# A change to a kernel

A Trainium2 kernel in raw Bass. Each change is traced through the code before it is run; then its result is given, and at the end why.

## The inputs

From the reference program:

~~~python
D_MODEL = 1024
BATCH = 1
SEQ = 512
DEPTH = 2
BLOCK = 128
A_HEADS = 8
A_HEAD_DIM = 64
A_WIDTH = A_HEADS * A_HEAD_DIM
DILATED = ((128, 1), (512, 4), (2048, 16))
B_WIDTH = D_MODEL - A_WIDTH
SCONV_WIDTH = 3
IN_SPLITS = (A_WIDTH, A_WIDTH, A_WIDTH, B_WIDTH, B_WIDTH, B_WIDTH)
IN_WIDTH = sum(IN_SPLITS)
RET_HEADS = 4
RET_KDIM = D_MODEL // RET_HEADS
RET_VDIM = 2 * D_MODEL // RET_HEADS
RET_CHUNK = 128
ROPE_BASE = 10000.0
D_FF = 2816
FFN_CONV_WIDTH = 3
EPS = 1e-6
N_EVEN = (DEPTH + 1) // 2
N_ODD = DEPTH // 2
HEAD_DIM = 64
NSA_HEADS = 8
NSA_KV_HEADS = 2
NSA_GROUP = NSA_HEADS // NSA_KV_HEADS
SB_HEADS = 8
CMP_BLOCK = 32
CMP_STRIDE = 16
SLC_BLOCK = 64
SLC_TOPK = 16
WINDOW = 512
WIN_QBLOCK = 128
SLC_QCHUNK = 64
SB_QBLOCK = 128
CONV_WIDTH = 3
ROPE_THETA = 10000.0
RMS_EPS = 1e-6
NEG_INF = -1e30
FORCE_BONUS = 1e4
NSA_WIDTH = NSA_HEADS * HEAD_DIM
KV_WIDTH = NSA_KV_HEADS * HEAD_DIM
SB_WIDTH = SB_HEADS * HEAD_DIM
IN_WIDTH_2 = sum(IN_SPLITS_2)
def setup_inputs(seed=0):
    out = dict(first_inputs(seed))
    for name, value in second_inputs(seed + 1).items():
        if name != "x":
            out[name + "_2"] = value
    return out
def setup_inputs(seed=0):
    import zlib
    import numpy as np
    out = dict(_drawn_inputs(seed))
    spreads = {}
    factors = {'even_q_gain': 8.0,
     'even_k_gain': 8.0,
     'ret_gn_gain': 5.057,
     'g_pre_mix_2': 2.805,
     'ck_pe_2': 8.0,
     'ck_b1_2': 26.536,
     'cv_pe_2': 8.0,
     'cv_b1_2': 35.29,
     'g_post_mix_2': 3.507,
     'g_pre_ffn_2': 3.097,
     'conv_b_2': 5.909,
     'g_post_ffn_2': 4.352}
    for name, (base, spread) in spreads.items():
        noise = np.random.default_rng([zlib.crc32(name.encode()), seed]).standard_normal(out[name].shape)
        drawn = base * np.exp(spread * noise) if base else spread * noise
        out[name] = jnp.asarray(drawn.astype(out[name].dtype))
    for name, factor in factors.items():
        out[name] = (out[name] * factor).astype(out[name].dtype)
    return out
~~~

## The kernel

This version passes the check below. Parts that the changes do not touch are left out, as marked.

~~~python
import math
from collections import namedtuple
from contextlib import ExitStack
import numpy as np
import concourse.bass as bass
from concourse import mybir
F32 = mybir.dt.float32
F32R = mybir.dt.float32r
I32 = mybir.dt.int32
ALU = mybir.AluOpType
ACT = mybir.ActivationFunctionType
AX = mybir.AxisListType
S = 512
NQ = 4
DT = 8
# ... lines 16 to 41 left out
        self.handle, self.count, self.at = handle, 0, {}
    def tell(self, *events, by=1):
        self.count += by
        for event in events:
            assert self.at.setdefault(event, self.count) == self.count, event
        return self.handle
# ... lines 48 to 50 left out
    def wait_ge(self, flag, event):
        if self.engine is None:
            return
        v = flag.at[event]
        if self.seen.get(id(flag), 0) < v:
            self.seen[id(flag)] = v
            self.engine.wait_ge(flag.handle, v)
# ... lines 58 to 60 left out
class Weights:
    def __init__(self):
        self.units, self.pieces, self.first, self.final, self.raws = [], [], {}, {}, {}
    def unit(self, src, width, piece):
        u = len(self.units)
        self.units.append((src, width, range(len(self.pieces), len(self.pieces) + width // piece if piece else len(self.pieces))))
        if piece:
            self.pieces += [(u, c, piece) for c in range(0, width, piece)]
    def stationary(self, src, u, keys, nk):
        base = len(self.pieces)
        for i in range(len(keys) * nk // 8):
            self.unit(src[u + i], UNIT, HALF)
        for i, k in enumerate(keys):
            self.first[k], self.final[k] = base + i * nk // 4, base + ((i + 1) * nk - 1) // 4
        return u + len(keys) * nk // 8
    def moving(self, src, u, key, n, per):
        self.first[key] = len(self.pieces)
        for k in range(0, DT, per):
            self.unit(src[u + k // per][:, 0:min(per, DT - k) * n], min(per, DT - k) * n, n)
        self.final[key] = len(self.pieces) - 1
    def raw(self, src, key):
        self.raws[key] = len(self.units)
        self.unit(src, UNIT, 0)
    def ahead(self, key):
        return min([self.final[key] + 3] + [self.final["n", l, 7] for l in range(2) if key[:2] == ("n", l)])
def weights(D):
    W = Weights()
# ... lines 88 to 95 stand in the diff
        W.stationary(D[f"w_up{f}"], u, [("up", f, i) for i in range(5, 2 * FT)], DT)
        W.stationary(D[f"w_down{f}"], 0, [("down", f, j) for j in range(DT)], FT)
    ffn(0)
    u = W.stationary(D["w_ret"], 0, [("r", "g")], 32)
    W.moving(D["w_ret_v"], 0, ("rv", 0), 512, 2)
    for h in range(4):
        u = W.stationary(D["w_ret"], u, [("rg", h, m) for m in range(4)], DT)
        if h < 3:
            u = W.stationary(D["w_ret"], u, [("rqk", h + 1, i) for i in range(4)], DT)
            W.moving(D["w_ret_v"], 4 * (h + 1), ("rv", h + 1), 512, 2)
    u = W.stationary(D["w_ret_out"], 0, [("ro", "g")], 48)
    W.stationary(D["w_ret_out"], u, [("ro", j) for j in range(3, DT)], 16)
    ffn(1)
    for l in range(2):
        u = W.stationary(D[f"w_in{l}"], 0, [("n", l, "g")], 40)
        u = W.stationary(D[f"w_in{l}"], u, [("n", l, j) for j in range(5, 8)], DT)
        for i in range(4):
            W.raw(D[f"w1_{l}"][i], ("w1", l, i))
        W.moving(D[f"w_tm{l}"], 0, ("tm", l), 280, 3)
        u = W.stationary(D[f"w_in{l}"], u, [("sb", l, j) for j in range(8)], DT)
        W.moving(D[f"w_sbv{l}"], 0, ("sbv", l), 512, 2)
        W.stationary(D[f"w_in{l}"], u, [("gm", l, j) for j in range(16)], DT)
        W.stationary(D[f"w_proj{l}"], 0, [("y", l, i) for i in range(16)], 4)
        W.stationary(D[f"w_out{l}"], 0, [("wo", l, j) for j in range(DT)], DT)
# ... lines 120 to 122 left out
class Kit:
    def wh(self, p, a, w):
        return self.WH[:, p % SPLIT * HALF + a:p % SPLIT * HALF + a + w]
    def wl(self, p, a, w):
        return self.WL[:, p % SPLIT * HALF + a:p % SPLIT * HALF + a + w]
    def raw(self, p):
        u, c, w = self.W.pieces[p]
        return self.RB[:, u % RING * UNIT + c:u % RING * UNIT + c + w]
    def slot(self, u):
        return self.RB[:, u % RING * UNIT:(u % RING + 1) * UNIT]
    def landed(self, u):
        return (self.F.land0, self.F.land1, self.F.land2, self.F.land3)[u % RING]
# ... lines 135 to 146 left out
    def den(self, t, u, a, n=1):
        at = 128 + 16 * (t % 2) + 4 * a + u
        return self.SM[:, at:at + n]
    def big(self, at, n=S):
        return self.BIG[:, at:at + n]
    def bigr(self, at, n=S):
        return self.BIGR[:, at:at + n]
    def cs(self, name, n=128):
        return self.C[:, CST[name]:CST[name] + n]
    def vec(self, name, i=0):
        return self.VC[:, VEC[name] + i:VEC[name] + i + 1]
    def up(self, i):
        return self.big((2 * FT - 1 - i) * S) if i < 10 else self.tmp(2 * i % 5)
# ... lines 160 to 165 left out
def bc(ap, dims):
    return bass.AP(ap.tensor, ap.offset, [list(ap.ap[0])] + [list(d) for d in dims])
def memory(nc, ctx):
    K = Kit()
    def sb(name, n, dt=F32):
        return ctx.enter_context(nc.sbuf_tensor(name, [128, n], dt))
    K.X = sb("x", DT * S)
    at = nc.sbuf_base
    K.XH = sb("xh", DT * S, F32R)
    K.XM = nc.alloc_sbuf_tensor_at("xm", [128, DT * S], F32, offset=at)
    K.XL = sb("xl", DT * S, F32R)
    K.RB = sb("ring", RING * UNIT)
    K.WH = sb("wh", SPLIT * HALF, F32R)
    K.WL = sb("wl", SPLIT * HALF, F32R)
# ... lines 180 to 186 stand in the diff
    K.ROPE = sb("rope", 2 * S)
    K.RSB = sb("rs", S)
    K.C = sb("cst", NCST)
    K.SM = sb("sm", 256)
    K.VC = sb("vec", NVEC)
    K.BK = [ctx.enter_context(nc.psum_tensor(f"bank{i}", [128, 512], F32)) for i in range(8)]
    K.F = Flags(*[Flag(ctx.enter_context(nc.semaphore(f"s_{name}"))) for name in FLAGS])
    K.place = {}
    B, BR, PP = K.BIG, K.BIGR, K.PP
# ... lines 196 to 202 stand in the diff
    K.RQ = [K.big(16384 + j * S) for j in range(4)]
    K.RV = B[:, 18432:20480]
    K.WT = [K.big(20480 + j * S) for j in range(4)]
    K.cosr, K.sinr = PP[:, 2048:2560], PP[:, 2560:3072]
    K.NQT = [K.big(j * S) for j in range(4)]
    K.KSL, K.KWN, K.KC, K.VCB = K.big(2048), K.big(2560), K.big(3072, 544), K.big(3616, 544)
    K.kcr, K.vcr = (t.rearrange("p (n r) -> p n r", r=16) for t in (K.KC, K.VCB))
    K.TM = K.big(4160, 1120)
    K.tmq = K.TM.rearrange("p (q n) -> p q n", q=NQ)
    K.SBQ = [K.big(5280 + j * S) for j in range(4)]
    K.SBK = [K.big(7328 + j * S) for j in range(4)]
    K.SBV, K.CS = K.big(9376, 2048), K.big(19616, 1024)
    K.GM = [K.big(11424 + j * S) for j in range(16)]
    K.ropes = [K.KC[:, 16:528], *K.NQT, K.KSL, K.KWN]
    K.hid, K.gates = K.big(20640, 128), K.big(20896, 96)
    K.gv = K.gates.rearrange("p (q n) -> p q n", q=NQ)
    K.kcc, K.vcc = K.big(20992, 64), B[0:64, 21056:21184]
    off = {3: 0, 2: 128, 1: 384, 0: 768}
    K.SPB = [K.big(2048 + off[0]), K.big(3328 + off[0]), K.big(20640 + off[0]), K.CS[:, 0:512]]
    K.SPH = [{kt: K.bigr(o + off[kt], S - 128 * kt) for kt in (1, 2, 3)} for o in (2048, 3328, 20640)]
    K.SPH.append({1: K.bigr(20128, 384), 2: K.bigr(4608, 256), 3: K.bigr(20512, 128)})
    K.SPL = [{kt: K.TMPR[:, o + off[kt]:o + off[kt] + S - 128 * kt] for kt in (1, 2, 3)} for o in (0, 768, 1536)]
    K.SPL.append({1: K.bigr(21920, 384), 2: K.TMPR[:, 2304:2560], 3: K.bigr(22304, 128)})
    K.TN = K.bigr(4864, 256)
# ... lines 227 to 229 left out
def even_steps(K):
    out = []
    for j in range(4):
        for qts in ((3,), (2, 0), (1,)):
            pairs = []
            for qt, at in zip(qts, (0, 384)):
                pairs.append([Unit(K.Q[j], K.Q[4 + j], lambda kt, h=2 * j + i: K.VT[:, kt * S + h * 64:kt * S + (h + 1) * 64],
                                   K.DIL, 64 * i, qt, at, ("qk", j), ("qk", 4 + j), ("freed", "e", "v", 3), True, True, None,
                                   None) for i in range(2)])
            out.append(Step(pairs, None, None, ("on", "e", j) if qts == (1,) else None, K.Q[j]))
    return out
def nsa_steps(K, l):
    out = []
    for j in range(4):
        for m, parts in enumerate((((3, 1, 0),), ((3, 2, 0),), ((2, 1, 0), (0, 1, 384)), ((2, 2, 0), (0, 2, 384)),
                                   ((1, 1, 0), (1, 2, 256)))):
            pairs = []
            for qt, br, at in parts:
                pair = []
                for kv in range(2):
                    h, v0 = 4 * kv + j, (br - 1) * 128 + 64 * kv
                    pair.append(Unit(K.NQT[j], (K.KSL, K.KWN)[br - 1], lambda kt, v0=v0: K.TM[:, kt * 280 + v0:kt * 280 + v0 + 64],
                                     K.cs("causal", 512), 64 * kv, qt, at, ("rope", l, 1 + j), ("rope", l, 4 + br),
                                     ("freed", "tm", l, 3), False, br == 2, K.gv[:, qt, 3 * h + br:3 * h + br + 1],
                                     ("gates", l)))
                pairs.append(pair)
            early = 0 if j == 0 and m == 0 else j + 1 if m == 2 and j < 3 else None
            out.append(Step(pairs, early, j if m == 0 else None, ("on", l, j) if m == 4 else None, K.NQT[j]))
    return out
# ... lines 259 to 265 stand in the diff
        ("n", 0): ("g_pre_mix_2", 0), ("f", 2): ("g_pre_ffn_2", 0), ("n", 1): ("g_pre_mix_2", 8), ("f", 3): ("g_pre_ffn_2", 8)}
POOLED = (("f", 2), ("n", 1), ("f", 3))
FUNC = (ACT.Silu, ACT.Silu, ACT.Gelu_apprx_tanh, ACT.Gelu_apprx_tanh)
def taps(K, f, i):
    c = i // 2 + i % 2 * FT
# ... lines 271 to 277 left out
def build(nc, D, out):
    with ExitStack() as ctx:
        K = memory(nc, ctx)
        K.D, K.out, K.W = D, out, weights(D)
# ... lines 282 to 301 left out
def sync_program(e, q, K):
    F, W = K.F, K.W
    e.dma_start(K.x(0), K.D["x"][:, 0:S]).then_inc(F.x0.tell("x", by=16), 16)
    for u, (src, width, pieces) in enumerate(W.units):
        if u >= RING:
            before = W.units[u - RING][2]
            for p in before:
                q.wait_ge(F.hi, ("piece", p))
                q.wait_ge(F.lo, ("piece", p))
            if len(before) == 0:
                q.wait_ge(F.attn, ("unit", u - RING))
        if u == 0:
            e.dma_start(K.slot(u)[:, 0:HALF], src[:, 0:HALF]).then_inc(F.first.tell("first", by=16), 16)
            e.dma_start(K.slot(u)[:, HALF:width], src[:, HALF:width]).then_inc(K.landed(u).tell(("unit", u), by=16), 16)
        else:
            e.dma_start(K.slot(u)[:, 0:width], src).then_inc(K.landed(u).tell(("unit", u), by=16), 16)
        if u == RING - 1:
            e.dma_start(K.VC[:, 8:NVEC], K.D["vec"][:, 8:NVEC]).then_inc(F.vec.tell("vec", by=16), 16)
            e.dma_start(K.C[:, :], K.D["cst"]).then_inc(F.cst.tell("cst", by=16), 16)
            e.dma_start(K.POSI, bass.AP(K.D["pos"].tensor, 0, [[0, 128], [1, S]])).then_inc(F.pos.tell("pos", by=16), 16)
            e.dma_start(K.DIL, K.D["dil"]).then_inc(F.dil.tell("dil", by=16), 16)
# ... lines 323 to 329 left out
    q.wait_ge(F.proj, ("tile", "down", 3, DT - 1))
def tensor_program(e, q, K):
    F, W, BK = K.F, K.W, K.BK
    vacated = {}
    at = [-1, 0]
    turn = [[5, 6, 7], 0]
    def empty(b):
        for flag, event in vacated.get(b, ()):
            q.wait_ge(flag, event)
# ... lines 339 to 342 left out
    def take():
        if at[1] == 0:
            at[0] += 1
        p, c = at[0], at[1]
        at[1] = (at[1] + 1) % 4
        return p, c
    def high(o, p, c, oh, start):
        if c == 0:
            q.wait_ge(F.hi, ("piece", p))
        e.matmul(o, K.wh(p, c * 128, 128), oh, start=start, stop=False, skip_group_check=True)
        if c == 0:
            q.wait_ge(F.lo, ("piece", p))
        e.matmul(o, K.wl(p, c * 128, 128), oh, start=False, stop=False, skip_group_check=True)
    def low(o, p, c, ol, stop, *events):
# ... lines 357 to 359 left out
        if events:
            m.then_inc(F.proj.tell(*events), 1)
# ... lines 362 to 369 left out
    def steps(key, nk, operand, freed, b=None, hooks={}):
        b = next_bank() if b is None else b
        K.place[key] = b
# ... lines 373 to 383 left out
        vacated[b] = [(freed, ("freed", *key))]
# ... lines 385 to 403 left out
    def by_token(key, n, s, flag, hooks={}):
        for k in range(DT):
            at[0] += 1
            p = at[0]
            q.wait_ge(F.hi, ("piece", p))
            q.wait_ge(F.act, ("xh", s, k))
            q.wait_ge(F.dve, ("xl", s, k))
            for i in range(NQ):
                if k == 0:
                    empty(i)
                    vacated[i] = [(flag, ("freed", *key, i))]
                c = slice(k * S + i * 128, k * S + (i + 1) * 128)
                o = BK[i][:, 0:n]
                e.matmul(o, K.XH[:, c], K.wh(p, 0, n), start=k == 0, stop=False)
                e.matmul(o, K.XL[:, c], K.wh(p, 0, n), start=False, stop=False)
                if i == 0:
                    q.wait_ge(F.lo, ("piece", p))
                m = e.matmul(o, K.XH[:, c], K.wl(p, 0, n), start=False, stop=k == DT - 1)
                events = [("tile", *key, i)] if k == DT - 1 else []
                if i == NQ - 1:
                    events.append(("piece", p))
                if events:
                    m.then_inc(F.proj.tell(*events), 1)
            if k in hooks:
                hooks[k]()
    def sums(s, slot, b=2, apart=None):
        q.wait_ge(F.pool if s in POOLED else F.dve, ("sq", s))
        q.wait_ge(F.cst, "cst")
        empty(b)
        vacated[b] = [(F.dve, ("ms", s))]
# ... lines 434 to 445 left out
        vacated[b] = [(freed, event)]
# ... lines 447 to 450 left out
    def norm(s, first=1, second=3):
# ... lines 452 to 458 left out
    def fills(gens):
        gens = list(gens)
        def fill(n):
            while n > 0 and gens:
                try:
                    next(gens[0])
                    n -= 1
                except StopIteration:
                    gens.pop(0)
        return fill
    half = [None]
    def soft(L, steps, fill, upto):
        n = len(steps)
        for t in range(n + 3):
# ... lines 473 to 499 left out
            fill(each // 2)
            if 0 <= t - 3 < n:
                step = steps[t - 3]
# ... lines 503 to 509 left out
                for pair in step.pairs:
                    for kt in range(pair[0].qt + 1):
                        for i, u in enumerate(pair):
# ... lines 513 to 520 left out
    def cmp_turn(l, j):
# ... lines 522 to 524 left out
        empty(b)
        for i in range(NQ):
            c0 = (4 * j + i) * 64
            m = e.transpose(BK[b][0:64, i * 128:(i + 1) * 128], K.CS[:, c0:c0 + 64], K.cs("ident"))
        m.then_inc(F.attn.tell(("ct", l, j)), 1)
        vacated[b] = [(F.act, ("ct", l, j))]
# ... lines 531 to 533 left out
    tile(("e", 3), DT, xn(s), F.dve, norm(s, 2, 4))
    for j in range(3):
        square_sums(j)
    for j in range(4, 8):
        tile(("e", j), DT, xn(s), F.dve)
# ... lines 539 to 559 stand in the diff
        q.wait_ge(F.act, ("oh", "e", k))
        return K.bigr(8192 + k * S)
    def mixed_low(k):
        q.wait_ge(F.dve, ("ol", "e", k))
        return K.bigr(12288 + k * S)
# ... lines 565 to 567 left out
    def hidden(f):
        def oh(k):
            q.wait_ge(F.act, ("hh", f, k))
            return K.bigr(k * S)
        def ol(k):
            q.wait_ge(F.dve, ("hl", f, k))
            return K.bigr((FT + k) * S)
# ... lines 575 to 639 left out
    for l in range(2):
        s = ("n", l)
        def rotated(r):
# ... lines 643 to 645 left out
            e.matmul(BK[b][:, :], K.cs("rot"), K.tmp(2 * r % 4), start=True, stop=True).then_inc(F.attn.tell(("rot", l, r)), 1)
# ... lines 647 to 658 left out
        for i in range(2):
# ... lines 660 to 666 left out
            for part in range(2):
                u = W.raws["w1", l, 2 * i + part]
                q.wait_ge(K.landed(u), ("unit", u))
# ... lines 670 to 675 left out
                m.then_inc(F.attn.tell(("cmp", l, i, part), ("unit", u)), 1)
# ... lines 677 to 712 left out
        fill = fills(steps(("gm", l, j), DT, xn(s), F.dve) for j in range(16))
# ... lines 714 to 766 left out
        vacated[4] = [(F.act, half[0])]
# ... lines 768 to 782 left out
def scalar_program(e, q, K):
    F, W, BK = K.F, K.W, K.BK
    nxt = [0]
    def hi_to(p):
        while nxt[0] <= min(p, len(W.pieces) - 1):
            i = nxt[0]
            nxt[0] += 1
            u, c, w = W.pieces[i]
            if i == 0:
                q.wait_ge(F.first, "first")
            else:
                q.wait_ge(K.landed(u), ("unit", u))
            if i >= SPLIT:
                q.wait_ge(F.proj, ("piece", i - SPLIT))
            e.activation(K.wh(i, 0, w), K.raw(i), ACT.Copy, bias=0.0, scale=1.0).then_inc(F.hi.tell(("piece", i)), 1)
    def hi_for(key):
        hi_to(W.ahead(key))
    def prescale(s, j):
        e.activation(K.xh(j), K.x(j), ACT.Copy, bias=0.0, scale=K.vec(GAIN[s][0], GAIN[s][1] + j)).then_inc(
            F.act.tell(("xh", s, j)), 1)
    def square(s, j, src):
        e.activation(K.tmp(j % 3), src, ACT.Square, bias=0.0, scale=1.0).then_inc(F.act.tell(("sq", s, j)), 1)
    def rs_row(s):
        q.wait_ge(F.stat, ("spread", s))
        e.activation(K.RSB[:, :], BK[3][:, :], ACT.Copy, bias=0.0, scale=1.0).then_inc(F.act.tell(("rs", s)), 1)
# ... lines 808 to 820 left out
    def square_qk(j):
# ... lines 822 to 824 left out
        e.activation(K.tmp(j % 5), K.Q[j], ACT.Square, bias=0.0, scale=1.0).then_inc(F.act.tell(("qksq", j)), 1)
    def by_token(key, n, dst, s, accum=None, hooks={}):
        for k in range(DT):
            hi_to(W.first[key] + k + 3)
            if k in hooks:
                hooks[k]()
        q.wait_ge(F.pool, ("rsn", s))
        for i in range(NQ):
            q.wait_ge(F.proj, ("tile", *key, i))
            if accum is None:
                e.activation(dst(i), BK[i][:, 0:n], ACT.Copy, bias=0.0, scale=K.SM[:, 224 + i:225 + i]).then_inc(
                    F.act.tell(("freed", *key, i)), 1)
            else:
                e.activation(dst(i), BK[i][:, 0:n], ACT.Identity, bias=0.0, scale=K.SM[:, 224 + i:225 + i],
                             accum_out=accum[:, i:i + 1]).then_inc(F.act.tell(("freed", *key, i)), 1)
    def soft(L, steps, after):
        n = len(steps)
        for t in range(n + 3):
            if t < n:
                j = steps[t].early
                if j is not None:
# ... lines 846 to 848 left out
                    e.activation(K.cp(j)[0:64, :], K.bank(("ct", L[1], j))[0:64, :], ACT.Copy, bias=0.0, scale=1.0).then_inc(
# ... lines 850 to 857 left out
            if 0 <= t - 2 < n:
                for i in range(2):
                    w = width(steps[t - 2])
# ... lines 861 to 863 left out
                    e.activation(K.pt(2 * (t - 2) + i)[:, 0:w], BK[2 + i][:, 0:w], ACT.Copy, bias=0.0, scale=1.0).then_inc(
                        F.act.tell(("pt", L, t - 2, i)), 1)
            if 0 <= t - 3 < n and steps[t - 3].done is not None:
                q.wait_ge(F.attn, ("values", L, t - 3))
                e.activation(steps[t - 3].out, BK[4][:, :], ACT.Copy, bias=0.0, scale=1.0).then_inc(
                    F.act.tell(steps[t - 3].done), 1)
    def split(s, srcs, j0):
        for j, (src, flag, event) in enumerate(srcs, j0):
            q.wait_ge(flag, event)
            e.activation(K.xh(j), src, ACT.Copy, bias=0.0, scale=1.0).then_inc(F.act.tell(("xh", s, j)), 1)
    s = ("e",)
    def first_tile(j):
# ... lines 876 to 880 left out
        if j == 0:
            hi_to(0)
        square(s, j, K.x(j))
    e.dma_start(K.VC[:, 0:8], K.D["vec"][:, 0:8]).then_inc(F.gain.tell("gain", by=16), 16)
    for i, (j0, j1) in enumerate(((1, 2), (2, 4), (4, 6), (6, 8))):
        e.dma_start(K.X[:, j0 * S:j1 * S], K.D["x"][:, j0 * S:j1 * S]).then_inc(
# ... lines 887 to 891 left out
    for j in range(3):
        square_qk(j)
    for j in range(3, 8):
        hi_for(("e", j))
        square_qk(j)
# ... lines 897 to 911 stand in the diff
        if t == 13:
            mixed(2)
    q.wait_ge(F.dve, "cos")
    soft(("e", 0), even_steps(K), sconv_to)
    q.wait_ge(F.attn, ("values", ("e", 0), 11))
    e.dma_start(K.PP[:, 0:6 * S], K.D["ret"]).then_inc(F.ret.tell("ret", by=16), 16)
# ... lines 918 to 929 left out
    def ffn(f, late, feed):
        s = ("f", f)
        def begin(i):
# ... lines 933 to 938 left out
            e.activation(K.tmp((2 * i + 1) % 5), K.up(i), ACT.Identity, bias=b, scale=w[2]).then_inc(
                F.act.tell(("tap", f, i)), 1)
        def end(i):
            j, t = i // 2, K.tmp((2 * i + 1) % 5)
            if i % 2 == 0:
                q.wait_ge(F.dve, ("taps", f, i))
                e.activation(t, t, FUNC[f], bias=0.0, scale=1.0).then_inc(F.act.tell(("gate", f, j)), 1)
            else:
                q.wait_ge(F.dve, ("glu", f, j))
                e.activation(K.bigr(j * S), t, ACT.Copy, bias=0.0, scale=1.0).then_inc(F.act.tell(("hh", f, j)), 1)
        group(("up", f, "g"), 5, feed, {} if late else {3: lambda: rs_row(s)})
        p = W.first["up", f, 5]
# ... lines 951 to 980 left out
    def ret_square(h):
        for m in range(4):
            q.wait_ge(F.dve, ("oa", h, m))
            e.activation(K.tmp(1 + m), K.OA[4 * h + m], ACT.Square, bias=0.0, scale=1.0).then_inc(F.act.tell(("rsq", h, m)), 1)
    def ret_out(h, m):
        q.wait_ge(F.dve, ("og", h, m))
        e.activation(K.bigr((4 * h + m) * S), K.tmp(m), ACT.Copy, bias=0.0, scale=1.0).then_inc(
# ... lines 988 to 990 left out
    for h in range(4):
        for m in range(4):
            hi_for(("rg", h, m))
            q.wait_ge(F.dve, ("freed", "rg", h, m))
            e.activation(K.GA[4 * h + m], K.GA[4 * h + m], ACT.Silu, bias=0.0, scale=1.0).then_inc(
# ... lines 996 to 1005 left out
    def post(s, key):
        for j in range(DT):
            hi_for((*key, j))
            q.wait_ge(F.proj, ("tile", *key, j))
# ... lines 1010 to 1020 left out
    for l in range(2):
# ... lines 1022 to 1028 left out
        for i in range(2):
            q.wait_ge(F.attn, ("cmp", l, i, 1))
            e.activation(K.hb(i), BK[i][:, 0:64], ACT.Copy, bias=0.0, scale=1.0).then_inc(F.act.tell(("hb", l, i)), 1)
# ... lines 1032 to 1034 left out
            e.activation(K.hid[:, 64 + 32 * i:95 + 32 * i], K.hid[:, 32 * i:32 * i + 31], ACT.Gelu_apprx_tanh,
                         bias=K.SM[:, 160 + i:161 + i], scale=1.0).then_inc(F.act.tell(("gel", l, i)), 1)
        def compressed():
            for kv in range(2):
# ... lines 1039 to 1041 left out
                e.activation(K.vcc[r, 64 * kv:64 * kv + 64], BK[5 + kv][r, 0:64], ACT.Copy, bias=0.0,
                             scale=1.0).then_inc(F.act.tell(("vcc", l, kv), *([("vcc", l)] if kv else [])), 1)
            q.wait_ge(F.dve, ("zero", l))
            e.activation(K.kcc[0:64, 0:31], BK[4][0:64, 0:31], ACT.Copy, bias=0.0, scale=1.0).then_inc(
                F.act.tell(("kc0", l)), 1)
            e.activation(K.kcc[64:128, 32:63], BK[4][64:128, 0:31], ACT.Copy, bias=0.0, scale=1.0).then_inc(
# ... lines 1048 to 1051 left out
        e.activation(K.gv, K.tmq[:, :, 256:280], ACT.Exp, bias=0.0, scale=-1.0).then_inc(F.act.tell(("gexp", l)), 1)
        q.wait_ge(F.dve, ("csub", l))
        c2d = bc(K.CS, [[32, 32], [1, 31]])
        e.activation(c2d, c2d, ACT.Exp, bias=0.0, scale=1.0).then_inc(F.act.tell(("cexp", l)), 1)
# ... lines 1056 to 1063 left out
        e.activation(K.TN, K.C[:, CST["tri"]:CST["tri"] + 256], ACT.Copy, bias=0.0, scale=1.0).then_inc(F.act.tell(("tn", l)), 1)
        for t in range(18):
            pair = (2 * t, 2 * t + 1)
            kt = 3 - t % 4
            if t < 16:
                if t and (t - 1) % 4 < 3:
                    for n in (2 * t - 2, 2 * t - 1):
# ... lines 1071 to 1074 left out
                        e.activation(K.SPH[m % 4][kt1], K.pr(n)[:, 0:S - kt1 * 128], ACT.Copy, bias=0.0, scale=1.0).then_inc(
                            F.act.tell(("sph", l, n)), 1)
                for n in pair:
                    a = K.pr(n)[:, 0:S - kt * 128]
                    q.wait_ge(F.dve, ("zmin", l, n))
                    e.activation(a, a, ACT.Exp, bias=0.0, scale=1.0).then_inc(F.act.tell(("zexp", l, n)), 1)
                for n in pair:
                    a = K.pr(n)[:, 0:S - kt * 128]
                    q.wait_ge(F.act, ("zexp", l, n))
                    e.activation(a, a, ACT.Ln, bias=K.cs("ones", 1), scale=1.0).then_inc(F.act.tell(("zln", l, n)), 1)
            merge_to(fill_nsa(22) + 4 * (t + 1))
            if 0 <= t - 1 < 16:
                for n in (2 * t - 2, 2 * t - 1):
# ... lines 1088 to 1091 left out
                    e.activation(K.pt(n)[:, 0:w], BK[n % 4][:, 0:w], ACT.Exp, bias=0.0, scale=1.0).then_inc(
                        F.act.tell(("w", l, n)), 1)
            if t == 17:
                q.wait_ge(F.proj, ("tile", "gm", l, 15))
                split(("y", l), [(K.NQT[j], F.act, ("on", l, j)) for j in range(4)], 0)
            if 0 <= t - 2 < 16 and (t - 2) % 4 == 3:
                j = (t - 2) // 4
                q.wait_ge(F.attn, ("pv", l, 2 * t - 3))
                e.activation(K.SBQ[j], BK[4][:, :], ACT.Copy, bias=0.0, scale=1.0).then_inc(F.act.tell(("os", l, j)), 1)
        split(("y", l), [(K.SBQ[j], F.act, ("os", l, j)) for j in range(4)], 4)
        for m in range(DT):
            for i in range(2):
                q.wait_ge(F.dve, ("freed", "gm", l, m + 8 * i))
                e.activation(K.GM[m + 8 * i], K.GM[m + 8 * i], ACT.Sigmoid, bias=0.0, scale=1.0).then_inc(
# ... lines 1106 to 1108 left out
            e.activation(K.bigr(m * S), K.GM[m], ACT.Copy, bias=0.0, scale=1.0).then_inc(F.act.tell(("yh", l, m)), 1)
# ... lines 1110 to 1112 left out
def vector_program(e, q, K):
    F, W, BK = K.F, K.W, K.BK
    nxt = [0]
    def lo_to(p):
        while nxt[0] <= min(p, len(W.pieces) - 1):
            i = nxt[0]
            nxt[0] += 1
            w = W.pieces[i][2]
            q.wait_ge(F.hi, ("piece", i))
            e.tensor_tensor(K.wl(i, 0, w), K.raw(i), K.wh(i, 0, w).bitcast(F32), ALU.subtract).then_inc(
                F.lo.tell(("piece", i)), 1)
    def lo_for(key):
        lo_to(W.ahead(key))
    def prescale(s, j):
        q.wait_ge(F.act, ("xh", s, j))
        e.scalar_tensor_tensor(out=K.xl(j), in0=K.x(j), scalar=K.vec(GAIN[s][0], GAIN[s][1] + j),
                               in1=K.xh(j).bitcast(F32), op0=ALU.mult, op1=ALU.subtract).then_inc(
# ... lines 1130 to 1136 left out
    def mean_square(s, n, b=2, width=NQ):
        q.wait_ge(F.stat, ("sums", s))
        e.tensor_scalar(K.SM[:, 0:width], BK[b][:, 0:width], 1.0 / n, EPS, ALU.mult, ALU.add).then_inc(
# ... lines 1140 to 1156 left out
    def times_rs(dst, key, s, *events):
        q.wait_ge(F.proj, ("tile", *key))
        q.wait_ge(F.act, ("rs", s))
        e.tensor_tensor(dst, K.bank(key)[:, :], K.RSB[:, :], ALU.mult).then_inc(F.dve.tell(("freed", *key), *events), 1)
    def by_token(key, hooks={}):
        for k in range(DT):
            lo_to(W.first[key] + k + 3)
            if k in hooks:
                hooks[k]()
# ... lines 1166 to 1196 left out
    def split(s, srcs, j0):
        for j, src in enumerate(srcs, j0):
            q.wait_ge(F.act, ("xh", s, j))
            e.tensor_tensor(K.xl(j), src, K.xh(j).bitcast(F32), ALU.subtract).then_inc(F.dve.tell(("xl", s, j)), 1)
    s = ("e",)
    def first_tile(j):
        if j == 0:
            lo_to(0)
# ... lines 1205 to 1207 left out
    def qk_tile(j):
# ... lines 1209 to 1211 left out
        times_rs(K.Q[j], key, s, ("qkraw", j))
# ... lines 1213 to 1224 left out
    e.tensor_scalar(T0, T0, K.cs("invf", 1), None, ALU.mult).then_inc(F.dve.tell("a1"), 1)
# ... lines 1226 to 1228 left out
    e.tensor_scalar(T1, T1, 12582912.0, None, ALU.subtract).then_inc(F.dve.tell("a3"), 1)
    c1 = 6.28125
    c2 = float(np.float32(np.round((2 * math.pi - c1) * 2 ** 21) / 2 ** 21))
    for i, c in enumerate((c1, c2, 2 * math.pi - c1 - c2)):
# ... lines 1233 to 1236 left out
    e.tensor_scalar(T0, T0, 3.1415925, -3.1415925, ALU.min, ALU.max).then_inc(F.dve.tell("angle"), 1)
    q.wait_ge(F.act, "half sin")
    e.tensor_tensor(T2, T2, T2, ALU.mult).then_inc(F.dve.tell("sin2"), 1)
    q.wait_ge(F.dve, "sin2")
    e.tensor_scalar(K.ROPE[:, 0:S], T2, -2.0, 1.0, ALU.mult, ALU.add).then_inc(F.dve.tell("cos"), 1)
# ... lines 1242 to 1252 stand in the diff
        c, t = K.tmp(2 * j % 4), K.tmp((2 * j + 1) % 4)
        w = [K.vec("sconv", 3 * j + n) for n in range(3)]
        key = ("ec", f)
        if part == 0:
            times_rs(c, key, s, ("c0", j))
            q.wait_ge(F.dve, ("c0", j))
            e.tensor_tensor(c, c, K.RSB[:, :], ALU.mult).then_inc(F.dve.tell(("c1", j)), 1)
        elif part == 1:
            q.wait_ge(F.proj, ("tile", *key))
# ... lines 1262 to 1271 left out
        else:
            q.wait_ge(F.dve, ("t2", j))
            e.tensor_tensor(t, t, K.RSB[:, :], ALU.mult).then_inc(F.dve.tell(("t3", j)), 1)
            q.wait_ge(F.proj, ("tile", *key))
# ... lines 1276 to 1278 left out
    def mixed(k):
        q.wait_ge(F.act, ("oh", "e", k))
        e.tensor_tensor(K.bigr(12288 + k * S), K.Q[k - 4] if k >= 4 else K.BT[k], K.bigr(8192 + k * S).bitcast(F32),
                        ALU.subtract).then_inc(F.dve.tell(("ol", "e", k)), 1)
    def sconv_to(t):
        steps = fill_even(min(t, 14))
        while done[0] < steps // 8:
# ... lines 1286 to 1292 stand in the diff
        if t == 14:
            mixed(2)
    q.wait_ge(F.act, "half sin")
    q.wait_ge(F.dil, "dil")
    soft(("e", 0), even_steps(K), sconv_to)
    for k in range(3, DT):
        mixed(k)
    def residual(key, s):
        for j in range(DT):
# ... lines 1302 to 1304 left out
            q.wait_ge(F.proj, ("tile", *at))
# ... lines 1306 to 1311 left out
    def ffn(f, late, feed):
# ... lines 1313 to 1335 left out
        def rest(j):
            q.wait_ge(F.act, ("hh", f, j))
            e.tensor_tensor(K.bigr((FT + j) * S), K.tmp((4 * j + 3) % 5), K.bigr(j * S).bitcast(F32), ALU.subtract).then_inc(
# ... lines 1339 to 1377 left out
    def rotate(h, which):
        keys = [("r", "g", 2 * which + i) if h == 0 else ("rqk", h, 2 * which + i) for i in range(2)]
        for i in range(2):
            q.wait_ge(F.proj, ("tile", *keys[i]))
# ... lines 1382 to 1392 left out
    def centre(h):
        for i in range(NQ):
            q.wait_ge(F.act, ("freed", "rv", h, i))
            e.tensor_scalar(K.SM[:, 148 + i:149 + i], K.SM[:, 144 + i:145 + i], -1.0 / 512, None, ALU.mult).then_inc(
# ... lines 1397 to 1399 left out
            e.tensor_scalar(v, v, K.SM[:, 148 + i:149 + i], None, ALU.add).then_inc(F.dve.tell(("rvc", h, i)), 1)
# ... lines 1401 to 1411 left out
    def ret_low(h, m):
        n = 4 * h + m
        q.wait_ge(F.act, ("oh", n))
        e.tensor_tensor(K.bigr(8192 + n * S), K.tmp(m), K.bigr(n * S).bitcast(F32), ALU.subtract).then_inc(
# ... lines 1416 to 1424 left out
    e.tensor_tensor(K.cosr, K.cosr, K.RSB[:, :], ALU.mult).then_inc(F.dve.tell("cosr"), 1)
    e.tensor_tensor(K.sinr, K.sinr, K.RSB[:, :], ALU.mult).then_inc(F.dve.tell("sinr"), 1)
# ... lines 1427 to 1486 left out
    for l in range(2):
        s = ("n", l)
        q.wait_ge(F.proj, ("tile", "down", 1 + l, DT - 1))
# ... lines 1490 to 1516 left out
        for i in range(2):
            hb, bias = K.hb(i), K.SM[:, 160 + i:161 + i]
            q.wait_ge(F.act, ("hb", l, i))
            e.tensor_tensor(bias, hb[:, 0:1], hb[:, 63:64], ALU.add).then_inc(F.dve.tell(("hbias", l, i)), 1)
            q.wait_ge(F.dve, ("hbias", l, i))
            e.tensor_tensor(bias, bias, K.vec("b1", 2 * l + i), ALU.add).then_inc(F.dve.tell(("hbias1", l, i)), 1)
# ... lines 1523 to 1530 left out
        e.memset(bc(K.CS[:, 31:32], [[32, 32], [1, 1]]), 0.0).then_inc(F.dve.tell(("zero", l)), 1)
# ... lines 1532 to 1539 left out
        for b in range(2):
# ... lines 1541 to 1546 left out
            m.then_inc(F.dve.tell(("cs", l, b)), 1)
# ... lines 1548 to 1550 left out
        q.wait_ge(F.dve, ("cs", l, 1))
        e.tensor_reduce(cm, call, AX.X, ALU.max).then_inc(F.dve.tell(("cmax", l)), 1)
        q.wait_ge(F.dve, ("cmax", l))
        e.tensor_tensor(call, call, cmb, ALU.subtract).then_inc(F.dve.tell(("csub", l)), 1)
# ... lines 1555 to 1577 left out
        for j in range(8):
            key = ("sb", l, j)
            lo_for(key)
            if j < 4:
                q.wait_ge(F.proj, ("tile", *key))
# ... lines 1583 to 1588 left out
        def merge_to(steps):
            steps = min(128, steps)
# ... lines 1591 to 1597 left out
        for t in range(18):
            if t < 16:
# ... lines 1600 to 1607 left out
                if t and (t - 1) % 4 < 3:
                    for n in (2 * t - 2, 2 * t - 1):
                        kt1, m1 = 3 - n % 8 // 2, (n // 8 * 2 + n % 2) % 4
                        q.wait_ge(F.act, ("sph", l, n))
                        e.tensor_tensor(K.SPL[m1][kt1], K.pr(n)[:, 0:S - kt1 * 128], K.SPH[m1][kt1].bitcast(F32),
                                        ALU.subtract).then_inc(F.dve.tell(("spl", l, n)), 1)
# ... lines 1614 to 1623 left out
        for m in range(DT):
            lo_for(("y", l, 2 * m))
            for i in range(2):
# ... lines 1627 to 1629 left out
                q.wait_ge(F.proj, ("tile", *key))
# ... lines 1631 to 1635 left out
            e.tensor_tensor(K.bigr((8 + m) * S), K.GM[m], K.bigr(m * S).bitcast(F32), ALU.subtract).then_inc(
# ... lines 1637 to 1652 left out
def gpsimd_program(e, q, K):
    F = K.F
    def root(s, at, width=NQ):
        q.wait_ge(F.dve, ("ms", s))
        q.wait_ge(F.cst, "cst")
        e.tensor_tensor(K.SM[:, at:at + width], K.SM[:, 0:width], K.cs("mhalf", width), ALU.pow).then_inc(
# ... lines 1659 to 1662 left out
    e.tensor_tensor(K.SM[:, 64:128], K.SM[:, 0:64], K.cs("mhalf", 64), ALU.pow).then_inc(F.pool.tell("qkrs"), 1)
# ... lines 1664 to 1722 left out
def constants():
# ... lines 1724 to 1728 left out
    put("ident", np.eye(128))
# ... lines 1730 to 1756 left out
    ang = inv[:, None] * np.arange(512, dtype=np.float32)[None, :]
    ret[:, 2048:2560] = np.cos(ang.astype(np.float64))
    ret[:, 2560:3072] = np.sin(ang.astype(np.float64))
    inv = (np.float32(10000.0) ** (-np.arange(32, dtype=np.float32) / np.float32(32))).astype(np.float32)
    put("invf", np.tile(inv, 4)[:, None])
# ... lines 1762 to 1768 stand in the diff
    t = w.reshape(k // 128, 128, m // 128, 128).transpose(2, 0, 1, 3)
    if order is not None:
        t = t[order]
    t = np.concatenate([t[:head].transpose(1, 0, 2, 3).reshape(-1, 128, 128), t[head:].reshape(-1, 128, 128)])
# ... lines 1773 to 1785 left out
def kernel(**inputs):
# ... lines 1787 to 1789 left out
    cst, sel, dil, ret = constants()
    arr = {"cst": cst, "sel": sel[None], "dil": dil, "ret": ret}
# ... lines 1792 to 1794 left out
    def put(name, x, at=0):
# ... lines 1796 to 1802 left out
    for l in range(2):
# ... lines 1804 to 1806 left out
        for i, c in enumerate(("k", "v")):
# ... lines 1808 to 1810 left out
    put("q_gain", np.tile(a["even_q_gain"][0], 2)[:, None])
    put("k_gain", np.tile(a["even_k_gain"][0], 2)[:, None])
# ... lines 1813 to 1816 left out
    arr["w_even"] = tiles(w, order, 3)
# ... lines 1818 to 1852 left out
    arrays, D = {}, {}
    for name, x in arr.items():
        x = np.ascontiguousarray(x)
        arrays[f"in_{name}"] = x
        D[name] = nc.dram_tensor(f"in_{name}", x.shape, mybir.dt.from_np(x.dtype), kind="ExternalInput").ap()
# ... lines 1858 to 1862 left out
~~~

## The check

Each version is built for the chip and then run in the instruction-level simulator with its race detector on. The run must end, and the outputs must be finite and agree with the reference within bounds. A version can fail by a data race, a semaphore race, a deadlock, NaN or inf, wrong values, a read of memory that it has not written, or a refusal by the build. The simulator fills memory that was never written with NaN and refuses most reads of bytes that still belong to an earlier tile. The race detector takes semaphore waits and drains, with what follows from them, as order. Queue order serves between TensorE's matmuls and transposes, except in the row-tile case below; on another engine it does not order a compute instruction's write after an earlier compute instruction's read, whatever the distance. It also counts as data races, when nothing orders them, two engines on one PSUM bank and 32-partition quadrant, reads included; two matmuls from different row tiles of one tiling mode into one bank and quadrant; and two Pool instructions in which different Q7 cores both read or both write the same 16 partitions, the cores being counted from each operand's start partition. A wait on an engine's compute instruction covers its earlier compute instructions. Most reads of SBUF or PSUM bytes last written under another tensor's name are refused, padding included.

## Change 1, to the kernel above

~~~diff
--- before.py
+++ after.py
@@ -88,8 +88,9 @@
     u = W.stationary(D["w_even"], 0, [("e", "g")], 24)
     u = W.stationary(D["w_even"], u, [("e", j) for j in range(3, 8)], DT)
     W.moving(D["w_even_v"], 0, ("e", "v"), 512, 2)
-    W.raw(D["sel"][0], "sel")
-    W.stationary(D["w_even"], u, [("ec", j) for j in range(12)], DT)
+    u = W.stationary(D["w_even"], u, [("ec", 0)], DT)
+    W.stationary(D["sel"], 0, ["sel"], DT)
+    W.stationary(D["w_even"], u, [("ec", j) for j in range(1, 12)], DT)
     W.stationary(D["w_even_out"], 0, [("eo", j) for j in range(DT)], DT)
     def ffn(f):
         u = W.stationary(D[f"w_up{f}"], 0, [("up", f, "g")], 40)
@@ -180,7 +181,9 @@
     at = nc.sbuf_base
     K.BIG = sb("big", 22528)
     K.BIGR = nc.alloc_sbuf_tensor_at("bigr", [128, 22528], F32R, offset=at)
+    at = nc.sbuf_base
     K.PP = sb("pp", 10 * S)
+    PPR = nc.alloc_sbuf_tensor_at("ppr", [128, 10 * S], F32R, offset=at)
     at = nc.sbuf_base
     K.TMP = sb("tmp", 5 * S)
     K.TMPR = nc.alloc_sbuf_tensor_at("tmpr", [128, 5 * S], F32R, offset=at)
@@ -196,7 +199,8 @@
     K.Q = [K.big(j * S) for j in range(8)]
     K.VT = B[:, 4096:6144]
     K.BT = [K.big(6144 + j * S) for j in range(4)]
-    K.DIL, K.RT = K.big(20640), B[0:16, 21152:21664]
+    K.DIL, K.RT = K.big(20640), K.bigr(21152)
+    K.HL = PPR[:, 2048:2240]
     K.POSI = PP[:, 0:S].bitcast(I32)
     K.GA = [K.big(j * S) for j in range(16)]
     K.OA = [K.big(8192 + j * S) for j in range(16)]
@@ -259,7 +263,7 @@
 def width(step):
     return sum((pair[0].qt + 1) * 128 for pair in step.pairs)
 def fill_even(t):
-    return 6 * (t + 1) + min(t + 4, 6)
+    return 8 + 88 * (t + 1) // 15
 def fill_nsa(t):
     return 2 * (t + 1) + (t + 1) // 2
 GAIN = {("e",): ("even_norm", 0), ("f", 0): ("ffn_norm", 0), ("r",): ("odd_norm", 0), ("f", 1): ("ffn_norm", 8),
@@ -539,21 +543,28 @@
         square_sums(j - 1)
     turn[0] = [5, 6, 7]
     by_token(("e", "v"), 512, s, F.act, {1: lambda: square_sums(7)})
-    q.wait_ge(F.pool, "qkrs")
+    q.wait_ge(F.dve, "qklow")
     for i in range(NQ):
-        m = e.transpose(BK[4][0:16, i * 128:(i + 1) * 128], K.SM[:, 64 + 16 * i:80 + 16 * i], K.cs("ident"))
+        m = e.transpose(BK[4][0:48, i * 128:(i + 1) * 128], K.HL[:, 48 * i:48 * i + 48].bitcast(F32), K.cs("ident"))
     m.then_inc(F.attn.tell("qkrow"), 1)
     fill = fills(steps(("ec", i), DT, xn(s), F.dve) for i in range(12))
-    fill(3)
-    u = W.raws["sel"]
-    q.wait_ge(K.landed(u), ("unit", u))
+    fill(8)
     q.wait_ge(F.act, "qkrow")
-    for j in range(8):
-        empty(j % 2)
-        m = e.matmul(BK[j % 2][:, :], K.slot(u)[0:16, j * 128:(j + 1) * 128], K.RT, start=True, stop=True)
-        m.then_inc(F.attn.tell(("sel", j), *([("unit", u)] if j == 7 else [])), 1)
-        vacated[j % 2] = [(F.dve, ("qk", j))]
+    for n, j in enumerate((0, 4, 1, 5, 2, 6, 3, 7)):
+        b = n % 4
+        empty(b)
+        p, c = take()
+        if c == 0:
+            q.wait_ge(F.hi, ("piece", p))
+            q.wait_ge(F.lo, ("piece", p))
+        m = e.matmul(BK[b][:, :], K.wh(p, c * 128, 128), K.RT, start=True, stop=True)
+        if c == 3:
+            m.then_inc(F.proj.tell(("piece", p), ("sel", j)), 1)
+        else:
+            m.then_inc(F.proj.tell(("sel", j)), 1)
+        vacated[b] = [(F.dve, ("qk", j))]
     half[0] = "qkrow"
+    vacated[4] = []
     soft(("e", 0), even_steps(K), fill, fill_even)
     vacated[4] = [(F.act, half[0])]
     def mixed(k):
@@ -897,15 +908,22 @@
     q.wait_ge(F.dve, "angle")
     e.activation(K.ROPE[:, S:2 * S], K.PP[:, S:2 * S], ACT.Sin, bias=0.0, scale=1.0).then_inc(F.act.tell("sin"), 1)
     e.activation(K.PP[:, 3 * S:4 * S], K.PP[:, S:2 * S], ACT.Sin, bias=0.0, scale=0.5).then_inc(F.act.tell("half sin"), 1)
-    by_token(("e", "v"), 512, lambda i: K.VT[:, i * S:(i + 1) * S], s)
+    def qk_high():
+        q.wait_ge(F.pool, "qkrs")
+        q.wait_ge(F.dve, "qkzero")
+        e.activation(bc(K.HL, [[48, 4], [1, 16]]), bc(K.SM[:, 64:128], [[16, 4], [1, 16]]), ACT.Copy, bias=0.0,
+                     scale=1.0).then_inc(F.act.tell("qkhigh"), 1)
+    by_token(("e", "v"), 512, lambda i: K.VT[:, i * S:(i + 1) * S], s, None, {6: qk_high})
+    hi_to(W.first["e", "v"] + DT + 2)
     q.wait_ge(F.attn, "qkrow")
-    e.activation(K.RT, BK[4][0:16, :], ACT.Copy, bias=0.0, scale=1.0).then_inc(F.act.tell("qkrow"), 1)
+    e.activation(K.RT[0:48, :], BK[4][0:48, :], ACT.Copy, bias=0.0, scale=1.0).then_inc(F.act.tell("qkrow"), 1)
+    hi_to(W.final["sel"] + 3)
     def mixed(k):
         q.wait_ge(F.act if k >= 4 else F.dve, ("on", "e", k - 4) if k >= 4 else ("bt", k))
         e.activation(K.bigr(8192 + k * S), K.Q[k - 4] if k >= 4 else K.BT[k], ACT.Copy, bias=0.0, scale=1.0).then_inc(
             F.act.tell(("oh", "e", k)), 1)
     def sconv_to(t):
-        hi_to(W.first["ec", 0] + (fill_even(min(t, 14)) - 1) // 4 + 3)
+        hi_to(W.first["sel"] + (fill_even(min(t, 14)) - 1) // 4 + 3)
         if t == 12:
             mixed(0)
             mixed(1)
@@ -1242,11 +1260,18 @@
     lo_to(W.first["e", "v"] + 1 + 3)
     q.wait_ge(F.stat, ("qksq", 7))
     e.tensor_scalar(K.SM[:, 0:64], BK[4][:, 0:64], 1.0 / 64, EPS, ALU.mult, ALU.add).then_inc(F.dve.tell("qkms"), 1)
-    by_token(("e", "v"))
+    e.tensor_scalar(K.RT, K.RSB[:, :], 0.0, None, ALU.mult).then_inc(F.dve.tell("qkrt"), 1)
+    e.tensor_scalar(K.HL, K.RSB[:, 0:192], 0.0, None, ALU.mult).then_inc(F.dve.tell("qkzero"), 1)
+    def qk_low():
+        q.wait_ge(F.act, "qkhigh")
+        e.tensor_tensor(bc(K.HL[:, 32:192], [[48, 4], [1, 16]]), bc(K.SM[:, 64:128], [[16, 4], [1, 16]]),
+                        bc(K.HL.bitcast(F32), [[48, 4], [1, 16]]), ALU.subtract).then_inc(F.dve.tell("qklow"), 1)
+    by_token(("e", "v"), {6: qk_low})
+    lo_to(W.final["sel"] + 2)
     q.wait_ge(F.vec, "vec")
-    for j in range(8):
-        q.wait_ge(F.attn, ("sel", j))
-        e.scalar_tensor_tensor(out=K.Q[j], in0=K.Q[j], scalar=K.vec("q_gain" if j < 4 else "k_gain"), in1=BK[j % 2][:, :],
+    for n, j in enumerate((0, 4, 1, 5, 2, 6, 3, 7)):
+        q.wait_ge(F.proj, ("sel", j))
+        e.scalar_tensor_tensor(out=K.Q[j], in0=K.Q[j], scalar=K.vec("q_gain" if j < 4 else "k_gain"), in1=BK[n % 4][:, :],
                                op0=ALU.mult, op1=ALU.mult).then_inc(F.dve.tell(("qk", j)), 1)
     def sconv(f):
         j, part = f // 3, f % 3
@@ -1286,7 +1311,7 @@
             lo_to(W.final["ec", done[0]] + 3)
             sconv(done[0])
             done[0] += 1
-        lo_to(W.first["ec", 0] + (steps - 1) // 4 + 3)
+        lo_to(W.first["sel"] + (steps - 1) // 4 + 3)
         if t == 13:
             mixed(0)
             mixed(1)
@@ -1762,7 +1787,7 @@
     sel = np.zeros((128, 1024), np.float32)
     for j in range(8):
         for i in range(128):
-            sel[2 * j + i // 64, j * 128 + i] = 1
+            sel[[2 * j + i // 64, 32 + 2 * j + i // 64], (0, 2, 4, 6, 1, 3, 5, 7)[j] * 128 + i] = 1
     return c, sel, dil.astype(np.float32), ret
 def tiles(w, order=None, head=0):
     k, m = w.shape
~~~

### Trace

1. The hunks in order.
- weights: "sel" changes from a raw unit to a stationary key of 2 pieces, placed after ("ec", 0).
- memory: `PPR` is an F32R alias "ppr" over "pp".
- `K.RT` becomes `bigr(21152)`, 128 x 512. `K.HL = PPR[:, 2048:2240]` is new.
- `fill_even` has a new formula.
- TensorE: transposes of HL into bank 4, `fill(8)`, sel matmuls on banks 0 to 3 told on F.proj, `vacated[4] = []`.
- ScalarE: `qk_high` writes HL, the copy writes `RT[0:48]`, new `hi_to` calls.
- VectorE: zeroing of RT ("qkrt") and HL ("qkzero"), `qk_low`, new order and banks.
- `sconv_to` bounds on both engines are based on `first["sel"]`.
- constants: two ones per column, permuted blocks.

2. Piece numbers. Let V = first["e","v"], 8 pieces. ("ec",0) holds V+8 and V+9, sel holds V+10 and V+11, ("ec",1) starts at V+12. `D["sel"]` is `sel[None]`, so `src[0]` is one unit of 1024. `fill(8)` takes 8 tiles, V+8 and V+9, and the 8 `take()` calls cover V+10 and V+11. ("piece", p) is told at c == 3 for both. The ("unit", u) event goes with the raw unit, and `sync_program` waits on hi and lo pieces instead. The stream stays aligned.

3. Fill counts. The old `fill_even(14)` = 90+6 = 96 and the new one = 8+88 = 96, all 12 x 8 steps. Old (-1) = 3 matched `fill(3)`, new (-1) = 8 matches `fill(8)`. Step n ≥ 8 lies in piece V+12+(n-8)//4 = first["sel"]+n//4, which is the new base. At t=0 there are 13 steps, last piece V+13, bound V+16. At t=14 the last piece is V+33 = final["ec",11]. The body of the TensorE `soft` is left out.

4. Selection values. For j=4, n=1 and the table gives (0,2,4,6,1,3,5,7)[4] = 1. For j=1, n=2 and the table gives 2. For j=7 both give 7. HL block i has the high part at 48i..48i+15 and the low part at 48i+32..48i+47; the last ends at 192. After the transpose, rows 0..15 are high and rows 32..47 low, matching rows r and 32+r of sel. Rows 48..127 of RT are zeros against zero weights. The sum restores the fp32 value.

5. Does the zeroing read unwritten memory? It reads `K.RSB`, already consumed by `times_rs(K.Q[j], ...)` after the wait on ("rs", s). RSB is finite, so times 0.0 gives 0 and no NaN.

6. Is the write to RT ordered? DVE writes all of RT ("qkrt") and nobody waits on that event by name. ScalarE waits "qkzero" in `qk_high`, a later DVE instruction, and a wait covers earlier ones. The ScalarE copy to `RT[0:48]` follows. TensorE waits F.act "qkrow" and earlier F.dve "qklow". Both writers are covered. RT spans 21152..21663 and DIL spans 20640..21151, so they are disjoint. RT is written and read under "bigr".

7. Who else uses PP 2048..2239? The printed uses are POSI 0..511, `PP[:, S:2*S]` and `PP[:, 3*S:4*S]` = 1536..2047; the definitions of T0..T2 are left out. HL is written whole by DVE under "ppr" before any read. `qk_high` waits "qkzero" and "qkrs". `qk_low` waits "qkhigh", which carries both. The transposes wait "qklow". `pr` and `pt` reuse in `soft` comes after ScalarE's wait on attn "qkrow", and DVE's wait on ("sel", j) follows the transposes on TensorE. The "ret" DMA rewrites 0..3071 under "pp" after ("values", ("e",0), 11), before `cosr` is read. Names match at each printed read.

8. Is there a cycle at hook 6? ScalarE runs `hi_to(V+9)`, then `qk_high`. "qkzero" is issued by DVE before its `by_token`, after "qkms", which needs ("qksq",7) from TensorE's hook 1, hence pieces V and V+1 only; `lo_to(V+4)` has supplied them. Pool's "qkrs" follows from SM[0:64]. DVE runs `lo_to(V+9)`, needing hi V+9, then waits "qkhigh". TensorE's `by_token` needs only pieces up to V+7. The chain is acyclic.

9. Is there a cycle over SPLIT? SPLIT is left out. ScalarE at k=7 runs `hi_to(V+10)` as before; the following `hi_to(V+10)` adds nothing. After the RT copy, `hi_to(V+14)` needs proj piece V+14-SPLIT. In `hi_for` the lookahead is `final+3`, issued before the key's tile, so SPLIT is likely at least 4. With 4, hi V+14 needs piece V+10, whose matmuls need "qkrow", hi and lo V+10, and banks 0..3 freed by ScalarE's `by_token`, all earlier. DVE's `lo_to(V+13)` needs hi V+13, hence piece V+9, told by `fill(8)`, which needs hi and lo V+8 and V+9, already done. For n=4, TensorE needs ("qk",0) from DVE after `lo_to(V+13)`, and hi V+11 needs piece V+7. No wait loops back.

10. PSUM banks 0..3. n=0..3 wait ("freed","e","v",n) through `empty`. n=4..7 wait ("qk", j) of 0, 4, 1, 5. DVE reads `BK[n % 4]` after ("sel", j), matching b. TensorE writes another bank meanwhile. `vacated` finishes as ("qk",2), ("qk",6), ("qk",3), ("qk",7) for `soft`; banks 2 and 3 now hold DVE events in place of the ScalarE ones, which TensorE has already waited. Whether `soft` calls `empty` on banks 2 and 3 at first use is left out, so this place is not closed by a printed line.

11. Bank 4. The transposes write quadrants 0 and 1; DVE's "qkms" read precedes "qklow" on DVE, so it is covered. ScalarE reads after attn "qkrow". `fill(8)` uses banks 5..7. `vacated[4] = []` leaves nothing to wait for on bank 4, and ScalarE's read is already covered, since TensorE waits F.act "qkrow" before the loop.

12. F.proj counts. ("sel", j) moves to F.proj with one increment per matmul, in TensorE order. The Trainium skill, "PSUM — Partial Sum Buffer", states that matmuls complete in program order, so each count names one instruction.

13. Legality. The transpose takes an fp32 view 128 x 48 with output at partition 0. The sel matmul is F32R by F32R with a full 128-row stationary tile, the dtype pairing of `high`. F32R data comes from ScalarE and DVE writes. `qk_low` has both SBUF inputs at partition 0. The Trainium skill does not say more on F32R outputs of `tensor_scalar`. The alias adds no space.

14. Weighing. No printed line gives a certain fault. The possible ones are bank 2 or 3 in `soft` (step 10) and an unprinted overlap of T0..T2 with HL. The riskiest new access is ScalarE's write of `RT[0:48]` over DVE's unawaited "qkrt" write, closed by `q.wait_ge(F.dve, "qkzero")`. The version is expected to pass.

Verdict before the run: it passes the check (chance of passing: 72 in 100).

### Result

The version passed the check. It also gave the right result on a Trainium2 chip.

## Why change 1 passed

A near version failed with a data race:

~~~text
RaceCondition: Single-core race (core 0)
WRITE(wh) without proper synchronization with prior op READ(wh) which is DVE instruction #65, but this WRITE is only synchronized with DVE instructions through #64.
Prior Instruction I-7333 : DVE TensorTensor wait:S[s_hi]>=27 out=[dt.float32r@wl_set+1024:[[2048, 128], [1, 512]]] in=[dt.float32@ring_set+1024:[[4096, 128], [1, 512]], dt.float32@wh_set+1024:[[2048, 128], [1, 512]]] op=AluOpType.subtract  update:S[s_lo]++1
Current Instruction I-2588 : ACT Activation wait:S[s_proj]>=35 out=[dt.float32r@wh_set+1024:[[2048, 128], [1, 512]]] in=[dt.float32@ring_set+3072:[[4096, 128], [1, 512]], 0, 1, 0] func=ActivationFunctionType.Copy  update:S[s_hi]++1
~~~

From that version to this one:

~~~diff
--- before.py
+++ after.py
@@ -557,4 +557,5 @@
         if c == 0:
             q.wait_ge(F.hi, ("piece", p))
+            q.wait_ge(F.lo, ("piece", p))
         m = e.matmul(BK[b][:, :], K.wh(p, c * 128, 128), K.RT, start=True, stop=True)
         if c == 3:
~~~

The weakest place is the reuse of a `wh` slot after a sel piece. The message shows `wh` rows of 2048 and pieces of 512, so SPLIT is 4. The weight list gives 6 + 10 pieces, so V = 16 and sel holds pieces 26 and 27.

I-7333 waits `s_hi>=27` and reads `wh+1024`: this is `lo_to` for piece 26. I-2588 writes `wh+1024` from `ring+3072`: this is piece 30, issued by `hi_to(W.final["sel"] + 3)`. Its guard for the slot is `q.wait_ge(F.proj, ("piece", i - SPLIT))`.

By the code's convention, ("piece", p) on F.proj frees the slot, so it must also cover VectorE's read of `wh`. `high` and `by_token` achieve this because they wait on F.lo before reading `wl`. The sel matmuls read only `K.wh`, so `q.wait_ge(F.lo, ("piece", p))` serves ordering alone. The check counts a wait, with what follows from it, as order: VectorE read, F.lo, TensorE, F.proj, ScalarE write.

Without that line TensorE tells piece 26 at n = 3 knowing VectorE only through #64, likely "qklow", which directly precedes `lo_to` for piece 26. Piece 27 is covered anyway: n = 4 waits ("qk", 0), issued after `lo_to(W.final["sel"] + 2)`. The near version on a chip: not run.

The trace in hindsight. The pass was forecast without finding the line that secures it. Step 9 came closest: it took SPLIT as likely at least 4 and listed "hi and lo V+10" as needs of the sel matmuls, but tested only for a cycle. It did not ask why a matmul that reads only `wh` waits on F.lo. Step 14 ranked the `RT[0:48]` write as riskiest; its closing by "qkzero" holds.

Steps 3, 7, 9 and 10 rested on left-out lines, and step 13 left F32R outputs of `tensor_scalar` open. The pass settles those doubts for the checker: banks 2 and 3 in `soft`, and T0..T2 against HL. The message confirms SPLIT = 4.

To carry over. When a new consumer of a ring slot reads only one of the slot's derived buffers and signals the event that frees the slot, list every engine that reads that slot. Check that the signal still follows a wait on each of them, including a wait whose data the new consumer never uses.
